# A change to a kernel

A Trainium2 kernel in raw Bass. Each change is traced through the code before it is run; then its result is given, and at the end why.

## The inputs

From the reference program:

~~~python
D_MODEL = 2048
BATCH = 1
SEQ = 256
DEPTH = 2
N_A_LAYERS = DEPTH // 2
N_B_LAYERS = DEPTH - N_A_LAYERS
MEM_LEN = 256
MEM_HEADS = 4
MEM_HEAD_DIM = 128
MEM_WIDTH = MEM_HEADS * MEM_HEAD_DIM
MIX_WIDTH = D_MODEL
POOL_WIDTH = MIX_WIDTH - MEM_WIDTH
POOL_WINDOWS = (2, 4, 8, 16)
N_POOL_GROUPS = len(POOL_WINDOWS)
POOL_GROUP = POOL_WIDTH // N_POOL_GROUPS
DIFF_HEAD_DIM = 64
DIFF_V_DIM = 2 * DIFF_HEAD_DIM
DIFF_HEADS = POOL_WIDTH // DIFF_V_DIM
DIFF_QK_WIDTH = DIFF_HEADS * DIFF_HEAD_DIM
DIFF_V_WIDTH = DIFF_HEADS * DIFF_V_DIM
KV_WIDTH = 2 * DIFF_QK_WIDTH + DIFF_V_WIDTH
ROPE_THETA = 500000.0
ROPE_DIM = DIFF_HEAD_DIM // 4
D_FF = 4 * D_MODEL
Q_BLOCK = 128
EPS = 1e-6
NEG_INF = -1e30
DEPTH_2 = 1
LRU_WIDTH = D_MODEL
LRU_BLOCKS = 16
LRU_BLOCK_DIM = LRU_WIDTH // LRU_BLOCKS
LRU_C = 8.0
CONV_WIDTH = 4
CONV_LEFT = 2
N_HEADS = 16
N_KV_HEADS = 4
HEAD_DIM = 128
GROUP = N_HEADS // N_KV_HEADS
ATTN_WIDTH = N_HEADS * HEAD_DIM
KV_WIDTH_2 = N_KV_HEADS * HEAD_DIM
def setup_inputs(seed=0):
    out = dict(first_inputs(seed))
    for name, value in second_inputs(seed + 1).items():
        if name != "x":
            out[name + "_2"] = value
    return out
def setup_inputs(seed=0):
    import zlib
    import numpy as np
    out = dict(_drawn_inputs(seed))
    spreads = {}
    factors = {'mix_norm': 5.922,
     'mem_norm': 8.0,
     'mem_q_norm': 8.0,
     'mem_k_norm': 8.0,
     'ffn_norm': 3.266,
     'kv_norm': 6.663,
     'k_norm': 8.0,
     'q_norm': 8.0,
     'subln_norm': 63.282,
     'norm_pre_w_2': 10.231,
     'conv_b_2': 16.898,
     'lru_b_r_2': 64.0,
     'lru_b_i_2': 64.0,
     'attn_sink_2': 200.0,
     'norm_post_w_2': 106.059}
    for name, (base, spread) in spreads.items():
        noise = np.random.default_rng([zlib.crc32(name.encode()), seed]).standard_normal(out[name].shape)
        drawn = base * np.exp(spread * noise) if base else spread * noise
        out[name] = __import__('jax').numpy.asarray(drawn.astype(out[name].dtype))
    for name, factor in factors.items():
        out[name] = (out[name] * factor).astype(out[name].dtype)
    return out
~~~

## The kernel

This version passes the check below. Parts that the changes do not touch are left out, as marked.

~~~python
import itertools
import math
from contextlib import ExitStack
import numpy as np
import concourse.bass as bass
from concourse import mybir
P = 128
TOK = 256
TB = TOK // P
D = 2048
NK = D // P
GW = 512
SLAB_K = 2
NSLAB = NK // SLAB_K
# ... lines 15 to 20 left out
POOLW = D - MEMW
WINDOWS = (2, 4, 8, 16)
PG = POOLW // len(WINDOWS)
# ... lines 24 to 30 left out
LB = 16
# ... lines 32 to 34 left out
UTW = TOK + 3
PCOL = {}
_at = 0
for _name, _n in (("mix0", NK), ("mix1", NK), ("ffn0", NK), ("ffn1", NK), ("kv", NK), ("mem0", NK),
# ... lines 39 to 50 left out
class N:
# ... lines 52 to 60 left out
    def v(self):
        return self.base if self.reg is None or self.coef == 0 else self.reg * self.coef + self.base
def at_least_one(n):
    return (n.base if isinstance(n, N) else n) > 0
def at(n):
    v = n.v if isinstance(n, N) else n
    assert not isinstance(v, int) or v > 0
    return v
class Group:
    def __init__(self, w, row, col, src, order=None, pieces=None, fold=None):
        self.w, self.row, self.col, self.src, self.fold = w, row, col, src, fold
        self.order = order or list(range(NSLAB))
        self.pieces = pieces
        self.need = {}
class Schedule:
    def __init__(self):
        self.groups = []
        self.woven = {}
        self.ends = {}
        self.lent = {}
        self.steps = {e: {} for e in ("pe", "act", "dve", "pool")}
        self.tails = 0
# ... lines 83 to 85 left out
        self.info = {}
        self.norms = 0
        self.loops = {}
    def group(self, *a, **k):
        self.groups.append(Group(*a, **k))
        return len(self.groups) - 1
    def at(self, eng, slab, name, *args):
        self.steps[eng].setdefault(slab, []).append((name, args))
    def weave(self, a, b, first):
        order = [(a, k) for k in first[0]] + [(b, k) for k in first[0]]
        for part in first[1:]:
            order += [(a, k) for k in part] + [(b, k) for k in part]
        assert len(order) == 2 * NSLAB
        for i, (g, k) in enumerate(order):
            begins = (g, k) == next(e for e in order if e[0] == g)
            self.woven[NSLAB * a + i] = (g, k, begins, all(e[0] != g for e in order[i + 1:]))
            self.ends[g] = NSLAB * a + i + 1
    def end(self, g):
        return self.ends.get(g, NSLAB * (g + 1))
    def slab_of(self, g, s):
        if NSLAB * g + s in self.woven:
            return self.woven[NSLAB * g + s]
        return g, self.groups[g].order[s], s == 0, s == NSLAB - 1
# ... lines 109 to 112 left out
    def tail(self, slab_pe, slab_split, source, dst, kt, gain=None, lent=None):
        t = self.tails
        self.tails += 1
        if lent is not None and lent != "sd":
            self.lent[lent + 2] = t + 1
        self.at("pe", slab_pe, "tail", t, source, lent)
        self.at("act", slab_split, "tail", t, dst, kt, gain, lent)
        self.at("dve", slab_split, "tail", t, dst, kt, gain, lent)
        return t
    def turned(self, slab_turn, slab_split, source, dst, kt, gain=None, room="u0"):
        t, n = self.tails, self.turns
        self.tails += 1
        self.turns += 1
        self.at("dve", slab_turn, "turn", t, source, room)
        self.at("pool", slab_turn, "shuffle", t, room)
        self.at("act", slab_split, "tail", t, dst, kt, gain, ("turned", n, room))
        self.at("dve", slab_split, "tail", t, dst, kt, gain, ("turned", n, room))
        return t
    def attention(self, j, p):
        for name, off in (("in", 0), ("score", 1), ("pt", 5), ("pv", 6), ("ot", 7)):
            self.at("pe", p + off, "att_" + name, j)
        for name, off in (("qk", 3), ("exp", 4), ("pt", 8), ("hi", 10)):
            self.at("act", p + off, "att_" + name, j)
# ... lines 136 to 145 left out
        for name, at in (("in", p), ("score", score), ("pt", pt)):
            self.at("pe", at, "dif_" + name, i)
        for name, at, *a in (("qk", p + 3), ("exp", score + 4, 0), ("exp", score + 5, 1), ("pt", pt + 3)):
            self.at("act", at, "dif_" + name, i, *a)
        for name, at, a in (("smx", score + 3, 0), ("smx", score + 4, 1), ("prob", score + 5, 0),
                            ("prob", score + 6, 1)):
            self.at("dve", at, "dif_" + name, i, a)
# ... lines 153 to 158 stand in the diff
        self.norms += 1
        self.at("act", square, "norm_square", *what, n)
        for part, s in zip(parts.get(what[0], ("sum", "root", "scale")), slabs, strict=True):
            self.at("dve", s, "norm_" + part, *what, n)
MEMJ, MEM1J = 0, MH // 2
# ... lines 164 to 166 left out
def plan():
    sc = Schedule()
    S = NSLAB
    g0 = sc.group("w_mem_kv0", 0, 0, 1)
    g1 = sc.group("w_mem_kv0", 0, GW, 1)
    for g, (a, b) in enumerate(((-1, -1), (-1, 0), (0, 2), (2, 4))):
        sc.tail(a, b, ("mem", g), 1, 4 * g, "mem0")
        sc.groups[g0].need[2 * g] = [("tail_lo", g + 1)]
# ... lines 175 to 179 left out
    for g, (a, b) in enumerate(((7, 9), (9, 11), (12, 14), (15, 17))):
        sc.tail(a, b, ("x0", g), 0, 4 * g, "mix0")
# ... lines 182 to 185 left out
    sc.groups[q].need[0] = [("tail_lo", sc.tails - 1)]
    sc.groups[q].need[S - 2] = [("tail_lo", sc.tails)]
# ... lines 188 to 204 left out
    for i, p in enumerate((S * us[2] + 5, S * out0, S * out0 + 2, S * out0 + 4)):
        need = us[(PG * (i + 1) - 1) // GW]
        sc.at("pool", 0, "pool_w", i)
        sc.at("pe", p, "pool_mix", i, need)
# ... lines 209 to 212 left out
    def project_out(layer, src, dst, rst_ffn, first_order=None, need=(), woven=None):
        gs = [sc.group(f"w_out{layer}", 0, GW * i, src, order=first_order if i == 0 else None) for i in range(4)]
        if woven:
            sc.weave(gs[0], gs[1], woven)
        for n, wanted in need:
            sc.groups[gs[0] + n // S].need[n % S] = [wanted]
        for i, g in enumerate(gs):
# ... lines 220 to 231 stand in the diff
        sc.tails += 4 * (NCHUNK - 1)
        sc.turns += 3 * (NCHUNK - 1)
        sc.staged += 4 * (NCHUNK - 1)
        c = NCHUNK - 1
        prev = len(sc.groups) - 1
        gs = [prev] + [sc.group(f"w_ff1{layer}", 0, D * c + GW * i, a) for i in range(1, 4)]
        for i, g in enumerate(gs):
            sc.epilogue(g, "relu2", rst, sc.staged, sc.tails)
            if i < 3:
                sc.turned(S * (g + 1) + 1, S * (g + 2) + 1, ("staged", sc.staged), z, 4 * i)
            else:
                sc.tail(S * (g + 1) + 3, S * (g + 1) + 5, ("staged", sc.staged), z, 4 * i)
            sc.staged += 1
        fs = []
# ... lines 246 to 258 stand in the diff
                 (6, ("pool_lo", 4))])
    ffn(0, 2, 0, 1, 3, None)
    def mixed(w, col, fold, pieces=None):
        return sc.group(w, 0, col, 0, pieces=pieces, fold=fold)
    k0 = mixed("w_kv", 0, "kv", True)
    w = S * k0
    q0 = mixed("w_in1", 0, "mix1", True)
    v0 = mixed("w_kv", 2 * QKW, "kv")
    mq = mixed("w_in1", POOLW, "mix1")
    m0 = sc.group("w_mem_kv1", 0, 0, 1)
    m1 = sc.group("w_mem_kv1", 0, GW, 1)
    k1 = mixed("w_kv", 256, "kv", True)
    q1 = mixed("w_in1", 256, "mix1", True)
    k2 = mixed("w_kv", 512, "kv", True)
    q2 = mixed("w_in1", 512, "mix1", True)
# ... lines 274 to 281 stand in the diff
        sc.groups[m0].need[2 * i] = [("tail_lo", sc.tails)]
    sc.info["head_tail"] = sc.tails
    for i, (kg, qg, vg) in enumerate(((k0, q0, v0), (k1, q1, v1), (k2, q2, v2))):
        sc.epilogue(kg, "store2", "kv", 3, 256 * i)
        sc.epilogue(qg, "store2", "u", 3, 256 * i)
        sc.epilogue(vg, "store", "kv", 3, 2 * QKW + GW * i)
# ... lines 288 to 292 left out
    sc.norm(("k", 0, k0), w + 9, slabs(10, 11, 12, 13))
# ... lines 294 to 303 left out
    sc.tail(w + 52, w + 54, ("sub", 0), 1, 0, "subln", lent=m1)
# ... lines 305 to 315 left out
    sc.tail(w + 98, w + 102, ("sub", 1), 1, 4, "subln", lent="sd")
    sc.quad(2, w + 102)
    sc.norm(("sub", 2, None), w + 105, slabs(106, 106, 106))
    sc.tail(w + 105, w + 108, ("sub", 2), 1, 8, "subln", lent="sd")
    project_out(1, 1, 0, 4, need=[(0, ("att_lo", B2J)), (4, ("tail_lo", sc.tails - 2)),
                                  (8, ("tail_lo", sc.tails - 1)), (12, ("tail_lo", sc.tails))],
                woven=((6, 7), (0, 1), (2, 3), (4, 5)))
# ... lines 323 to 330 stand in the diff
        sc.at("dve", S * (g + 1) + 4, "rope2", "u", i, g)
    k = sc.group("w_in_2", 0, 3 * D, 0)
    v = sc.group("w_in_2", 0, 3 * D + GW, 0)
    sc.epilogue(k, "store", "k2", 5, 0, late=True)
    sc.epilogue(v, "store", "v2", 5, 0, late=True)
# ... lines 336 to 338 left out
    for i, g in enumerate(ga):
        sc.epilogue(g, "silu", sc.halves, sc.tails, i, 0, late=True)
        sc.at("pool", S * (g + 1) + 3, "gate_store", i, g)
        sc.halves += 1
    ul = [sc.group("w_in_2", 0, GW * i, 0) for i in range(4)]
# ... lines 344 to 357 stand in the diff
        sc.attention(B2J + j, S * (ga[1] + j) + 4)
    ml = [sc.group("w_in_2", 0, 4 * D + 2 * GW + GW * i, 0) for i in range(8)]
    for i, g in enumerate(ml):
        sc.epilogue(g, "sigm", sc.halves, sc.tails, 4, i, late=True)
        sc.at("pool", S * (g + 1) + 3, "merge_store", i, g)
# ... lines 363 to 375 left out
    for i in range(4):
        a = sc.group("w_proj_a_2", 0, GW * i, 2)
        b = sc.group("w_proj_b_2", 0, GW * i, 1)
        if i == 0:
            sc.groups[a].need[0] = [("lru_lo", LB - 2)]
            sc.groups[a].need[S - 1] = [("lru_lo", LB)]
            sc.groups[b].need[0] = [("att_lo", NJOB)]
# ... lines 383 to 389 stand in the diff
        if i == 0:
            sc.groups[g].need[0] = [("tail_lo", sc.tails - 1)]
            sc.groups[g].need[S - 2] = [("tail_lo", sc.tails)]
        sc.epilogue(g, "last", i)
    return sc
def build(nc, A, out):
    f32, f32r = mybir.dt.float32, mybir.dt.float32r
    ALU, ACT, AX = mybir.AluOpType, mybir.ActivationFunctionType, mybir.AxisListType
    sc = plan()
    S = NSLAB
    GALL = len(sc.groups)
    ctx = ExitStack()
    with ctx:
        place = {}
        def sb(name, cols, dt=f32):
            at = nc.sbuf_base
            place[name] = (at, at + 4 * cols)
            return ctx.enter_context(nc.sbuf_tensor(name, [P, cols], dt))
        def sem(name):
            return ctx.enter_context(nc.semaphore(name))
        raw = sb("raw", RAW * SLAB)
        whi, wlo = sb("whi", RAW * SLAB, f32r), sb("wlo", RAW * SLAB, f32r)
        sets = [(sb("set0_hi", NK * TOK, f32r), sb("set0_lo", NK * TOK, f32r)),
# ... lines 413 to 415 left out
        kv = sb("kv", TB * 2 * POOLW)
# ... lines 417 to 430 left out
        sets.append(tuple(nc.alloc_sbuf_tensor_at(n, [P, NK * TOK], f32r, offset=at[0])
                          for n, at in (("set2_hi", place["x"]), ("set2_lo", place["u"]))))
        poolm = kv[:, 0:8 * TOK]
        mem = kv[:, 8 * TOK:8 * TOK + TB * D]
        pw = kv[:, 8 * TOK:8 * TOK + 2 * PGT * PG]
        ut = kv[:, 0:LB * UTW]
        lw = kv[:, LB * UTW:LB * UTW + 2 * 4 * P]
        ga = kv[:, LB * UTW + 8 * P:LB * UTW + 8 * P + 4 * P]
        addend = kv[:, LB * UTW + 8 * P:LB * UTW + 8 * P + 2 * TOK]
        w = TB * GW
        rooms = {"u0": (u[:, 0:w], u[:, w:2 * w]), "u1": (u[:, 2 * w:3 * w], u[:, 3 * w:4 * w]),
                 "values": (kv[:, 2 * w:3 * w], kv[:, 5 * w:6 * w]), "kv": (kv[:, 4 * w:5 * w], kv[:, 5 * w:6 * w]),
                 "x": (x[:, 2 * w:3 * w], x[:, 3 * w:4 * w])}
        gt = x
        y = kv[:, 0:TB * D]
# ... lines 446 to 461 left out
        tp = ctx.enter_context(nc.psum_tensor("tp", [P, 4 * TOK], f32))
        sd = ctx.enter_context(nc.psum_tensor("sd", [P, 4 * TOK], f32))
        def gain_of(gain, kt):
            c = PCOL.get(gain, 0) + kt
            return head_gain if gain == "subln" else par[:, c:c + 1]
# ... lines 467 to 472 left out
        def quad_bank(i):
            lent = sc.info["pv"][i]
            return tp if lent is None else acc[lent % 2]
        pair_score, pair_prob = (tp, sd), (prob, prob_b)
        def tail_bank(lent):
            if isinstance(lent, tuple):
                return rooms[lent[2]][1].rearrange("p (q n t) -> p n q t", q=4, t=32)
            if lent == "sd":
                return sd
            return tp if lent is None else acc[lent % 2]
        def in_blocks(t):
            return t.rearrange("p (n q t) -> p n q t", q=4, t=32)
# ... lines 485 to 496 left out
        names = ("tail_tp", "tail_hi", "tail_lo", "shuffled", "staged", "x_stat", "rstd_ok", "stage_th",
# ... lines 498 to 511 left out
        sm = {n: sem(n) for n in names}
# ... lines 513 to 520 left out
        def rows_of(s):
            return [(t, slice((s % RAW) * SLAB + GW * t, (s % RAW) * SLAB + GW * (t + 1))) for t in range(SLAB_K)]
# ... lines 523 to 526 left out
        def gout(g):
            g = g if isinstance(g, N) else N(g)
            return out_of[g.base % 2], at(g.half() + 1)
        def headwise(kind, i):
# ... lines 531 to 539 left out
            if kind == "k":
                return [kv[:, 2 * POOLW * b:2 * POOLW * b + 2 * QKW]
                        .rearrange("p (m c) -> p m c", m=2)[:, :, 256 * i:256 * (i + 1)]
                        .rearrange("p m (h d) -> p m h d", d=DK) for b in range(TB)], DK, 1, sm["k_norm"]
            return [kv[:, 2 * POOLW * b + 2 * QKW + GW * i:2 * POOLW * b + 2 * QKW + GW * (i + 1)]
# ... lines 545 to 553 left out
        def loads(g, s):
            per = S // RAW
            pieces = [i for i, info in enumerate(sc.groups) if info.pieces]
# ... lines 557 to 560 left out
        def segments():
            g = 0
            while g < GALL:
# ... lines 564 to 566 left out
                else:
                    yield "group", g, sc.groups[g]
                    g += 1
        def loop_groups(info, c):
            n = info["layer"]
# ... lines 572 to 575 left out
        def ut_tiles(kt, n):
            return ut.rearrange("p (n t) -> p n t", t=UTW)[:, kt:kt + n, 2:2 + TOK]
        def source_ready(eng, src):
# ... lines 579 to 581 left out
            elif kind == "mem1":
                eng.wait_ge(sm["mem2b_in" if src[1] % 2 else "mem2a_in"], at(16 * (src[1] // 2 + 1)))
            elif kind == "sub":
                eng.wait_ge(sm["sub_ok"], at(src[1] + 1))
            elif kind == "x0":
                eng.wait_ge(sm["x_in"], 16)
            elif kind == "x":
                s, n = gout(src[2])
                eng.wait_ge(s, n)
            elif kind == "out":
                s, n = gout(src[1])
                eng.wait_ge(s, n)
            elif kind == "staged":
                eng.wait_ge(sm["staged"], at(src[1] + 1))
        def source_rows(src, b):
# ... lines 597 to 599 left out
            if kind == "sub":
                return kv[:, 2 * POOLW * b + 2 * QKW + GW * src[1]:][:, 0:GW]
# ... lines 602 to 609 left out
        def _(sp):
            def slab(g, s, w, row, col, k, pieces=None):
# ... lines 612 to 617 left out
                if isinstance(rows, int):
# ... lines 619 to 627 left out
                else:
                    c = col.v
                    src = src[:, c:c + GW] if isinstance(c, int) else src[:, bass.ds(c, GW)]
# ... lines 631 to 636 left out
            for kind, g, info in segments():
                if kind == "group":
                    for s in range(S):
# ... lines 640 to 642 left out
                        of = sc.groups[of]
# ... lines 644 to 657 left out
        def _(pool):
# ... lines 659 to 715 left out
                    dma(dst[:, :, k, :], A[w][0, :, n].rearrange("d i j -> i d j"))\
                        .then_inc(sm[f"lw{n % 2}_in"], 16)
            def x_back(a):
                pool.wait_ge(mm, at(S * (a + 1)))
                pool.wait_ge(sm["x_out"], 16)
                dma(x[:], x_dram).then_inc(sm["x_again"], 16)
                dma(gpost, A["post"]).then_inc(sm["post_in"], 16)
            def shuffle(t, room):
                blocks, turned = rooms[room]
                pool.wait_ge(sm["tail_tp"], at(t + 1))
                for q in range(4):
                    for d in range(4):
                        dma(turned[32 * d:32 * (d + 1), 256 * q:256 * (q + 1)],
                            blocks[32 * q:32 * (q + 1), 256 * d:256 * (d + 1)]).then_inc(sm["shuffled"], 16)
            steps = dict(shuffle=shuffle, pool_w=pool_w, mem_again=mem_again, x_spill=x_spill, gate_store=gate_store,
                         gate_load=gate_load, merge_store=merge_store, merge_load=merge_load, lru_w=lru_w,
                         x_back=x_back)
            slabs = sorted(sc.steps["pool"])
            for g, info in list(sc.loops.items()) + [(GALL + 1, None)]:
                while slabs and slabs[0] < S * g:
                    for name, args in sc.steps["pool"][slabs.pop(0)]:
                        steps[name](*args)
                if info:
                    for c, k in itertools.product(range(NCHUNK - 1), range(3)):
                        shuffle(4 * c + info["tail0"] + k, "u0")
        @block.scalar
        def _(act):
            A_ = nc.scalar.activation
            chain = [0]
            def link(ins):
                chain[0] += 1
                ins.then_inc(sm["act_step"], 1)
                act.wait_ge(sm["act_step"], chain[0])
            def hi(g, s, fold=None):
# ... lines 750 to 753 left out
                c = slice((s % RAW) * SLAB, (s % RAW + 1) * SLAB)
                if fold is None:
                    A_(whi[:, c], raw[:, c], ACT.Copy).then_inc(w_hi, 1)
                    return
                for t, c in rows_of(s):
                    ins = A_(whi[:, c], raw[:, c], ACT.Copy, scale=gain_of(fold, SLAB_K * s + t))
                ins.then_inc(w_hi, 1)
            def acc_of(g):
                g = g if isinstance(g, N) else N(g)
                act.wait_ge(mm, at(sc.end(g.base) if g.reg is None else g * S + S))
                return acc[g.base % 2], out_of[g.base % 2]
            def scaled(g, k, dst):
                act.wait_ge(sm["rstd_ok"], at(k + 1))
                a, done = acc_of(g)
                for b in range(TB):
                    ins = A_(dst[b], a[:, GW * b:GW * (b + 1)], ACT.Copy, scale=rstd[k][:, b:b + 1])
# ... lines 770 to 774 left out
            def epi_store(g, where, k, col):
                if where == "u":
                    dst = [u[:, D * b + col:D * b + col + GW] for b in range(TB)]
                elif where == "kv":
                    dst = [kv[:, 2 * POOLW * b + col:2 * POOLW * b + col + GW] for b in range(TB)]
# ... lines 780 to 783 left out
            def epi_store2(g, where, k, col):
                act.wait_ge(sm["rstd_ok"], at(k + 1))
                a, done = acc_of(g)
                for b in range(TB):
                    dst = u[:, D * b:D * b + 2 * QKW] if where == "u" else kv[:, 2 * POOLW * b:2 * POOLW * b + 2 * QKW]
                    dst = dst.rearrange("p (m c) -> p m c", m=2)[:, :, col:col + GW // 2]
                    ins = A_(dst, a[:, GW * b:GW * (b + 1)].rearrange("p (m c) -> p m c", m=2), ACT.Copy,
                             scale=rstd[k][:, b:b + 1])
                ins.then_inc(done, 1)
            def epi_relu2(g, k, q, tails=None):
# ... lines 794 to 797 left out
                for b in range(TB):
                    ins = A_(stage_a[:, GW * b:GW * (b + 1)], a[:, GW * b:GW * (b + 1)], ACT.Relu,
                             scale=rstd[k][:, b:b + 1])
# ... lines 801 to 805 left out
            def epi_tanh(g, n, tails, stored, merged):
# ... lines 807 to 809 left out
                for b in range(TB):
                    ins = A_(stage_a[:, GW * b:GW * (b + 1)], a[:, GW * b:GW * (b + 1)], ACT.Tanh,
                             scale=half_rstd[:, b:b + 1])
                ins.then_inc(sm["stage_th"], 1)
            def epi_last(g, i):
                a, _ = acc_of(g)
                for b in range(TB):
                    ins = A_(qk[:, GW * b:GW * (b + 1)], a[:, GW * b:GW * (b + 1)], ACT.Square,
                             accum_out=fin_ss[:, 4 * b + i:4 * b + i + 1])
                ins.then_inc(sm["ysq_ok"], 1)
            def x_stat(k, i, g=None):
                if g is not None:
                    s, n = gout(g)
                    act.wait_ge(s, n)
                elif k == 0:
# ... lines 825 to 830 left out
                for b in range(TB):
                    ins = A_(qk[:, GW * b:GW * (b + 1)], t[:, D * b + GW * i:D * b + GW * (i + 1)],
                             ACT.Square, accum_out=sumsq[k][:, 4 * b + i:4 * b + i + 1])
                ins.then_inc(sm["x_stat"], 1)
            def norm_square(kind, i, g, n):
                if g is None:
# ... lines 837 to 842 left out
                for b, t in enumerate(views):
                    ins = A_(squares(t, d, b), t, ACT.Square)
                ins.then_inc(sm["norm_square"], 1)
            def tail(t, dst, kt, gain, lent=None):
                t = t if isinstance(t, N) else N(t)
                tp = tail_bank(lent)
                if isinstance(lent, tuple) and dst == "gt":
                    act.wait_ge(sm["x_out"], 16)
                if isinstance(lent, tuple):
                    act.wait_ge(sm["shuffled"], at((lent[1] + 1) * 256))
                else:
                    act.wait_ge(sm["tail_tp"], at(t + 1))
                if isinstance(lent, tuple):
                    if dst == "ut":
                        for j in range(2):
                            o = ut_tiles(kt + j, 1)[:, 0].rearrange("p (b q t) -> p b q t", b=TB, q=4)
                            ins = A_(o, tp[:, TB * j:TB * (j + 1)], ACT.Copy)
                    elif dst == "gt":
                        ins = A_(in_blocks(gt[:, TOK * kt:TOK * (kt + 2)]), tp[:, 0:2 * TB], ACT.Copy)
# ... lines 862 to 870 stand in the diff
                    act.wait_ge(sm["x_out"], 16)
                    ins = A_(gt[:, TOK * kt:TOK * (kt + 2)], tp[:, 0:2 * TOK], ACT.Copy)
                elif gain is None:
                    ins = A_(sets[dst][0][:, TOK * kt:TOK * (kt + 4)], tp[:], ACT.Copy)
                else:
                    for j in range(4):
                        ins = A_(sets[dst][0][:, TOK * (kt + j):TOK * (kt + j + 1)],
                                 tp[:, TOK * j:TOK * (j + 1)], ACT.Copy, scale=gain_of(gain, kt + j))
                ins.then_inc(sm["tail_hi"], 1)
            def mk_t(l):
                act.wait_ge(sm["mk_tp"], at(l + 1))
                A_(mkv[:, 0:4 * TOK], sd[:], ACT.Copy,
                   scale=par[:, PCOL[f"mk{l}"]:PCOL[f"mk{l}"] + 1]).then_inc(sm["mk_t"], 1)
            def att_qk(j):
                act.wait_ge(sm["att_in"], at(j + 1))
                if j < B2J:
                    c = PCOL[f"mq{j // (MH // 2)}"]
                    ins = A_(qk[:, 0:2 * TOK], sd[:, 0:2 * TOK], ACT.Copy, scale=par[:, c:c + 1])
                else:
                    ins = A_(qk[:, 0:3 * TOK], sd[:, 0:3 * TOK], ACT.Copy)
                ins.then_inc(sm["att_qk"], 1)
            def att_exp(j):
                act.wait_ge(sm["att_smx"], at(j + 1))
                _, nmx, den, _ = stats[0]
                if j < B2J:
                    for r in range(4):
                        ins = A_(prob[:, TOK * r:TOK * (r + 1)], sd[:, TOK * r:TOK * (r + 1)], ACT.Exp,
                                 bias=nmx[:, r:r + 1], scale=query_scales(j)[:, r // 2, r % 2:r % 2 + 1],
# ... lines 899 to 901 left out
                A_(esink, esink, ACT.Exp)
                for r in range(4):
                    pr = prob[:, TOK * r:TOK * (r + 1)]
                    ins = A_(pr, pr, ACT.Exp, bias=nmx[:, r:r + 1], accum_out=den[:, r:r + 1])
                ins.then_inc(sm["att_exp"], 1)
            def att_pt(j):
                act.wait_ge(sm["att_pt"], at(j + 1))
                A_(qk[:], sd[:], ACT.Copy).then_inc(sm["att_ptc"], 1)
            def dif_qk(i):
# ... lines 911 to 913 left out
                for m in range(2):
                    c = slice(2 * TOK * m, 2 * TOK * (m + 1))
                    ins = A_(qk[:, c], sd[:, c], ACT.Copy, scale=hgain[:, m:m + 1])
                ins.then_inc(sm["dif_qk"], 1)
            def dif_exp(i, hh):
                act.wait_ge(sm["dif_smx"], 2 * i + hh + 1)
                _, nmx, den, _ = stats[hh]
                for r in range(4):
                    pr = causal(pair_prob[hh], r)
                    ins = A_(pr, pr, ACT.Exp, bias=nmx[:, r:r + 1], scale=pair_scales(i, hh)[:, r // 2, r % 2:r % 2 + 1],
                             accum_out=den[:, r:r + 1])
                ins.then_inc(sm["dif_exp"], 1)
            def dif_pt(i):
                act.wait_ge(sm["dif_pt"], i + 1)
                A_(pair_t(i)[:, :, 0:3 * P], two(tp, 2 * TOK)[:, :, 0:3 * P], ACT.Copy).then_inc(sm["dif_ptc"], 1)
            def dif_out(i):
                act.wait_ge(sm["dif_pv"], i + 1)
                o = tokens(kv, 2 * QKW + GW * i, GW, 2 * POOLW)
                A_(o.rearrange("p b (h d) -> p h b d", d=DV),
                   quad_bank(i)[:].rearrange("p (h b d) -> p h b d", h=4, b=TB), ACT.Copy).then_inc(sm["dif_o"], 1)
            def att_dst(j):
                return NK - MH + 2 * (j % 2) if j < B2J else 2 * (j - B2J)
            def att_hi(j):
                act.wait_ge(sm["att_ot"], at(j + 1))
                kt = att_dst(j)
                A_(sets[1][0][:, TOK * kt:TOK * (kt + 2)], sd[:, 0:2 * TOK], ACT.Copy).then_inc(sm["att_hi"], 1)
            def pool_mid(i):
                act.wait_ge(sm["pool_mix"], at(i + 1))
                A_(qk[:, 0:PGT * TOK], sd[:, 0:PGT * TOK], ACT.Copy).then_inc(sm["pool_mid"], 1)
            def pool_hi(i):
                act.wait_ge(sm["pool_mm"], at(i + 1))
                for t in range(PGT):
                    kt = PGT * i + t
                    c = PCOL["pscale"] + kt
                    ins = A_(sets[1][0][:, TOK * kt:TOK * (kt + 1)], sd[:, TOK * t:TOK * (t + 1)], ACT.Copy,
                             scale=par[:, c:c + 1])
                ins.then_inc(sm["pool_hi"], 1)
            def gates(n):
# ... lines 952 to 955 left out
                for d in range(2):
                    for k in range(2):
                        c = (2 + k) * 2 * LB + LB * d + n
                        o = (2 * k + d) * TOK
                        ins = A_(prob[:, o:o + TOK], sd[:, (2 * d + k) * TOK:(2 * d + k + 1) * TOK],
                                 ACT.Tanh, bias=lruc[:, c:c + 1], scale=0.5)
                link(ins)
                for d in range(2):
                    th = prob[:, d * TOK:(d + 1) * TOK]
                    c, m = LB * d + n, 2 * LB + LB * d + n
                    A_(qk[:, d * TOK:(d + 1) * TOK], th, ACT.Exp,
                       bias=lruc[:, m:m + 1], scale=lruc[:, m:m + 1])
                    ins = A_(qk[:, (2 + d) * TOK:(3 + d) * TOK], th, ACT.Tanh,
                             bias=lruc[:, c:c + 1], scale=lruc[:, c:c + 1])
                ins.then_inc(sm["gates_ok"], 1)
            def root(n):
                act.wait_ge(sm["lru_sq"], n + 1)
                A_(addend, addend, ACT.Sqrt, scale=0.25).then_inc(sm["lru_root"], 1)
            def lru_hi(n):
                act.wait_ge(sm["lru_ok"], at(n + 1))
                A_(sets[2][0][:, TOK * n:TOK * (n + 1)], scan[:, 0:TOK], ACT.Copy).then_inc(sm["lru_hi"], 1)
            def lambda_exps():
                act.wait_ge(sm["lamx_ok"], 1)
                A_(lamv[:, 2:4], lamv[:, 0:2], ACT.Exp).then_inc(sm["lame_ok"], 1)
                A_(lruc[:, 6 * LB:8 * LB], lruc[:, 0:2 * LB], ACT.Exp, scale=-1.0).then_inc(sm["lexp_ok"], 1)
            steps = dict(lambda_exps=lambda_exps, norm_square=norm_square, epi_memk=epi_memk, epi_memv=epi_memv,
                         epi_store=epi_store, epi_store2=epi_store2,
                         epi_relu2=epi_relu2, epi_stage=epi_stage, epi_silu=epi_tanh, epi_sigm=epi_tanh,
                         epi_last=epi_last, x_stat=x_stat, tail=tail, mk_t=mk_t, att_qk=att_qk,
# ... lines 985 to 998 left out
            for kind, g, info in segments():
# ... lines 1000 to 1003 left out
                else:
                    with act.Fori(0, NCHUNK - 1) as c:
                        cc = N(0, 1, c)
                        for k in range(8):
                            for s in range(S):
                                hi(cc * 8 + (g + k), s)
                                q = cc * 4 + (info["staged0"] + k)
                                t = cc * 4 + (info["tail0"] + k)
                                if s == 1 and 1 <= k < 4:
                                    n = cc * 3 + (info["turn0"] + k - 1)
                                    tail(cc * 4 + (info["tail0"] + k - 1), info["z"], 4 * (k - 1), None, ("turned", n, "u0"))
                                if s == 1 and k < 4:
                                    epi_relu2(cc * 8 + (g + k - 1), info["rst"], q, t)
                                if s == 5 and k == 3:
                                    tail(t, info["z"], 4 * k, None)
            run(S * GALL + 1)
        @block.vector
        def _(dve):
            V = nc.vector
            chain = [0]
            def link(ins):
                chain[0] += 1
                ins.then_inc(sm["dve_step"], 1)
                dve.wait_ge(sm["dve_step"], chain[0])
            def lo(g, s, fold=None):
                dve.wait_ge(w_hi, at(g * S + (s + 1)))
                if fold is not None:
                    for t, c in rows_of(s):
                        ins = V.scalar_tensor_tensor(out=wlo[:, c], in0=raw[:, c], scalar=gain_of(fold, SLAB_K * s + t),
                                                     in1=whi[:, c].bitcast(f32), op0=ALU.mult, op1=ALU.subtract)
                    ins.then_inc(w_lo, 1)
                    return
                c = slice((s % RAW) * SLAB, (s % RAW + 1) * SLAB)
                V.tensor_tensor(wlo[:, c], raw[:, c], whi[:, c].bitcast(f32), ALU.subtract).then_inc(w_lo, 1)
            def acc_of(g):
                g = g if isinstance(g, N) else N(g)
                dve.wait_ge(mm, at(sc.end(g.base) if g.reg is None else g * S + S))
# ... lines 1041 to 1069 left out
            def epi_silu(g, n, tails, stored, merged):
# ... lines 1071 to 1074 left out
                for b in range(TB):
                    c = slice(GW * b, GW * (b + 1))
# ... lines 1077 to 1100 left out
            def tail(t, dst, kt, gain, lent=None):
                t = t if isinstance(t, N) else N(t)
                tp = tail_bank(lent)
                dve.wait_ge(sm["tail_hi"], at(t + 1))
                if isinstance(lent, tuple) and dst == "ut":
                    for j in (2, 3):
                        o = ut_tiles(kt + j, 1)[:, 0].rearrange("p (b q t) -> p b q t", b=TB, q=4)
                        ins = V.tensor_copy(o, tp[:, TB * j:TB * (j + 1)])
                    ins.then_inc(sm["tail_lo"], 1)
                    return
                if isinstance(lent, tuple) and dst == "gt":
                    V.tensor_copy(in_blocks(gt[:, TOK * (kt + 2):TOK * (kt + 4)]), tp[:, 2 * TB:4 * TB])\
                        .then_inc(sm["tail_lo"], 1)
                    return
                if dst == "ut":
                    V.tensor_copy(ut_tiles(kt + 2, 2), tp[:, 2 * TOK:4 * TOK].rearrange("p (n t) -> p n t", n=2))\
                        .then_inc(sm["tail_lo"], 1)
                    return
                if dst == "gt":
                    V.tensor_copy(gt[:, TOK * (kt + 2):TOK * (kt + 4)], tp[:, 2 * TOK:4 * TOK])\
# ... lines 1121 to 1135 stand in the diff
                else:
                    for j in range(4):
                        c = slice(TOK * (kt + j), TOK * (kt + j + 1))
                        ins = V.scalar_tensor_tensor(out=l[:, c], in0=tp[:, TOK * j:TOK * (j + 1)],
                                                     scalar=gain_of(gain, kt + j), in1=h[:, c].bitcast(f32),
                                                     op0=ALU.mult, op1=ALU.subtract)
                ins.then_inc(sm["tail_lo"], 1)
            def turn(t, source, room):
                source_ready(dve, source)
                if room == "x":
                    dve.wait_ge(sm["x_out"], 16)
                for b in range(TB):
                    o = rooms[room][0].rearrange("p (d m b t) -> p b m d t", d=4, m=4, b=TB)[:, b]
# ... lines 1149 to 1165 left out
            def norm_root(kind, i, g, n):
# ... lines 1167 to 1172 left out
                elif kind == "mq":
                    V.tensor_scalar(to, to, d ** -0.5, None, ALU.mult).then_inc(told, 1)
                    dve.wait_ge(told, i + 1)
            def norm_scale(kind, i, g, n):
# ... lines 1177 to 1180 left out
                if table is None:
# ... lines 1182 to 1200 left out
            def rope(views, half, tables):
# ... lines 1202 to 1215 left out
                for b, t in enumerate(views):
                    V.tensor_tensor(t[..., 0:half], tmp[4 * b], tmp[4 * b + 1], ALU.subtract)
# ... lines 1218 to 1228 left out
            def att_smx(j):
# ... lines 1230 to 1253 left out
                link(V.tensor_tensor(esink.rearrange("p (h b) -> p h b", b=TB), sk,
                                     mx.rearrange("p (h b) -> p h b", b=TB), ALU.subtract))
# ... lines 1256 to 1312 left out
            def att_lo(j):
                dve.wait_ge(sm["att_hi"], at(j + 1))
                kt = NK - MH + 2 * (j % 2) if j < B2J else 2 * (j - B2J)
                c = slice(TOK * kt, TOK * (kt + 2))
                h, l = sets[1]
                V.tensor_tensor(l[:, c], sd[:, 0:2 * TOK], h[:, c].bitcast(f32), ALU.subtract)\
                    .then_inc(sm["att_lo"], 1)
            def pool_lo(i):
                dve.wait_ge(sm["pool_hi"], at(i + 1))
                h, l = sets[1]
                for t in range(PGT):
                    kt = PGT * i + t
                    c = slice(TOK * kt, TOK * (kt + 1))
                    p = PCOL["pscale"] + kt
                    ins = V.scalar_tensor_tensor(out=l[:, c], in0=sd[:, TOK * t:TOK * (t + 1)],
                                                 scalar=par[:, p:p + 1], in1=h[:, c].bitcast(f32),
                                                 op0=ALU.mult, op1=ALU.subtract)
                ins.then_inc(sm["pool_lo"], 1)
            def lru_const():
                pad = ut.rearrange("p (n t) -> p n t", t=UTW)
                V.memset(pad[:, :, 0:2], 0.0)
                V.memset(pad[:, :, UTW - 1:UTW], 0.0).then_inc(sm["ut_pad"], 1)
            def conv(n):
                dve.wait_ge(sm["tail_hi"], at(sc.info["ut"] + n // 4 + 1))
                dve.wait_ge(sm["tail_lo"], sc.info["ut"] + n // 4 + 1)
# ... lines 1338 to 1344 left out
                link(V.tensor_scalar(xh, ut[:, base:base + TOK], par[:, pc:pc + 1],
                                     par[:, PCOL["convb"] + n:PCOL["convb"] + n + 1], ALU.mult, ALU.add))
                for k in range(1, 4):
                    ins = V.scalar_tensor_tensor(out=xh, in0=ut[:, base + k:base + k + TOK],
# ... lines 1349 to 1353 left out
            def lru_square(n):
# ... lines 1355 to 1361 left out
                for d in range(2):
                    c = slice((2 + d) * TOK, (3 + d) * TOK)
# ... lines 1364 to 1367 left out
            def lru(n):
# ... lines 1369 to 1374 left out
                V.tensor_tensor(scan[:, 0:TOK], scan[:, 0:TOK], gt[:, TOK * n:TOK * (n + 1)], ALU.mult)\
                    .then_inc(sm["lru_ok"], 1)
            def lru_lo(n):
                dve.wait_ge(sm["lru_hi"], at(n + 1))
                h, l = sets[2]
                c = slice(TOK * n, TOK * (n + 1))
                V.tensor_tensor(l[:, c], scan[:, 0:TOK], h[:, c].bitcast(f32), ALU.subtract)\
# ... lines 1382 to 1398 left out
            def lambda_done():
                dve.wait_ge(sm["lame_ok"], 1)
                link(V.tensor_tensor(lamv[:, 2:3], lamv[:, 3:4], lamv[:, 2:3], ALU.subtract))
# ... lines 1402 to 1436 left out
            steps = dict(lambda_sums=lambda_sums, lambda_done=lambda_done, softplus=softplus,
                         epi_add=epi_add, epi_relu2=epi_relu2, epi_stage=None, epi_silu=epi_silu,
                         epi_sigm=epi_sigm, epi_proj_a=epi_proj_a, epi_proj_b=epi_proj_b, x_rstd=x_rstd,
                         tail=tail, turn=turn, norm_sum=norm_sum, norm_root=norm_root, norm_scale=norm_scale,
# ... lines 1441 to 1452 left out
            for kind, g, info in segments():
# ... lines 1454 to 1457 left out
                else:
                    with dve.Fori(0, NCHUNK - 1) as c:
                        cc = N(0, 1, c)
                        for k in range(8):
                            for s in range(S):
                                lo(cc * 8 + (g + k), s)
                                q = cc * 4 + (info["staged0"] + k)
                                t = cc * 4 + (info["tail0"] + k)
                                if s == 1 and 1 <= k < 4:
                                    tail(cc * 4 + (info["tail0"] + k - 1), info["z"], 4 * (k - 1), None, ("turned", None, "u0"))
                                if s == 1 and k < 4:
                                    epi_relu2(cc * 8 + (g + k - 1), info["rst"], q, t)
                                if s == 1 and k < 3:
                                    turn(t, ("staged", q), "u0")
                                if s == 5 and k == 3:
                                    tail(t, info["z"], 4 * k, None)
# ... lines 1474 to 1482 left out
            for i in range(2 * TB):
                b, c = i // 2, slice(D // 2 * i, D // 2 * (i + 1))
# ... lines 1485 to 1487 left out
        def _(pe):
            T = nc.tensor
            def slab(g, s, of, k, src, begins, ends):
                pe.wait_ge(w_lo, at(g * S + (s + 1)))
                a = acc[of.base % 2]
                if begins:
                    if of.base >= 2:
                        pe.wait_ge(out_of[of.base % 2], at(of.half()))
                    if of.reg is None and of.base in sc.lent:
                        pe.wait_ge(sm["tail_lo"], sc.lent[of.base])
                h, l = sets[src]
                for t in range(SLAB_K):
                    kt = k * SLAB_K + t
                    c = slice((s % RAW) * SLAB + GW * t, (s % RAW) * SLAB + GW * (t + 1))
                    for b in range(TB):
                        tok = slice(TOK * kt + P * b, TOK * kt + P * (b + 1))
                        first, last = begins and t == 0, ends and t == SLAB_K - 1
# ... lines 1505 to 1509 left out
            def tail(t, src, lent=None):
                t = t if isinstance(t, N) else N(t)
                tp = tail_bank(lent)
                source_ready(pe, src)
                if lent == "sd":
                    pe.wait_ge(sm["dif_smx"], 2 * NPAIR)
                elif lent is not None:
                    pe.wait_ge(*gout(lent))
                if at_least_one(t):
                    pe.wait_ge(sm["tail_lo"], at(t))
                for j in range(4):
                    for b in range(TB):
                        o = TOK * j + P * b
                        ins = T.transpose(tp[:, o:o + P], source_tile(src, j, b), ident)
                ins.then_inc(sm["tail_tp"], 1)
# ... lines 1525 to 1598 left out
            def dif_score(i):
                pe.wait_ge(sm["dif_qk"], i + 1)
                if i == 0:
                    pe.wait_ge(sm["tail_lo"], sc.info["head_tail"])
# ... lines 1603 to 1683 left out
            for kind, g, info in segments():
# ... lines 1685 to 1691 left out
                else:
                    with pe.Fori(0, NCHUNK - 1) as c:
                        cc = N(0, 1, c)
                        for k, (w, r, col, src) in enumerate(loop_groups(info, cc)):
                            for s in range(S):
                                if k == 3 and s in (0, S - 4, S - 2):
                                    ready = info["tail0"] + {0: 2, S - 4: 3, S - 2: 4}[s]
                                    pe.wait_ge(sm["tail_lo"], at(cc * 4 + ready))
# ... lines 1700 to 1721 left out
        src, dst = tok[:, None], tok[None, :]
# ... lines 1723 to 1731 left out
            "kv": tiles(inputs["kv_norm"]), "mem0": tiles(inputs["mem_norm"][0]),
# ... lines 1733 to 1763 left out
~~~

## The check

Each version is built for the chip and then run in the instruction-level simulator with its race detector on. The run must end, and the outputs must be finite and agree with the reference within bounds. A version can fail by a data race, a semaphore race, a deadlock, NaN or inf, wrong values, a read of memory that it has not written, or a refusal by the build. The simulator fills memory that was never written with NaN and refuses most reads of bytes that still belong to an earlier tile.

## Change 1, to the kernel above

~~~diff
--- before.py
+++ after.py
@@ -153,6 +153,9 @@
     def quad(self, i, p):
         self.at("pe", p, "dif_pv", i)
         self.at("act", p + 3, "dif_out", i)
+    def fed_late(self, g):
+        for k, left in ((0, 2), (NSLAB - 4, 1), (NSLAB - 2, 0)):
+            self.groups[g].need[k] = [("tail_lo", self.tails - left)]
     def norm(self, what, square, slabs):
         parts = {"q": ("sum", "root", "rope"), "k": ("sum", "root", "scale", "rope"), "mq": ("sum", "root")}
         n = self.norms
@@ -220,12 +223,14 @@
             e = sc.end(g)
             sc.epilogue(g, "add", GW * i)
             sc.at("act", e + 1, "x_stat", rst_ffn, i, g)
-            sc.tail(e + 3, e + 5, ("x", i, g), dst, 4 * i, f"ffn{layer}")
+            if i < 3:
+                sc.turned(e + 1, e + 9, ("x", i, g), dst, 4 * i, f"ffn{layer}", room=f"u{i % 2}")
+            else:
+                sc.tail(e + 3, e + 5, ("x", i, g), dst, 4 * i, f"ffn{layer}")
         sc.at("dve", S * (gs[3] + 1) + 2, "x_rstd", rst_ffn)
     def ffn(layer, rst, a, z, next_rst, next_gain):
         first = sc.group(f"w_ff1{layer}", 0, 0, a)
-        sc.groups[first].need[0] = [("tail_lo", sc.tails - 1)]
-        sc.groups[first].need[S - 2] = [("tail_lo", sc.tails)]
+        sc.fed_late(first)
         sc.loops[first + 1] = dict(layer=layer, tail0=sc.tails, staged0=sc.staged, turn0=sc.turns, rst=rst, a=a, z=z)
         for _ in range(8 * (NCHUNK - 1)):
             sc.group(None, 0, 0, a)
@@ -246,13 +251,15 @@
         for i in range(4):
             g = sc.group(f"w_ff2{layer}", D * c, GW * i, z)
             if i == 0:
-                for k, left in ((0, 2), (S - 4, 1), (S - 2, 0)):
-                    sc.groups[g].need[k] = [("tail_lo", sc.tails - left)]
+                sc.fed_late(g)
             sc.epilogue(g, "add", GW * i)
             sc.at("act", S * (g + 1) + 1, "x_stat", next_rst, i, g)
             fs.append(g)
         for i, g in enumerate(fs):
-            sc.tail(S * (g + 1) + 3, S * (g + 1) + 5, ("x", i, g), a, 4 * i, next_gain)
+            if i < 3:
+                sc.turned(S * (g + 1) + 1, S * (g + 2) + 1, ("x", i, g), a, 4 * i, next_gain)
+            else:
+                sc.tail(S * (g + 1) + 3, S * (g + 1) + 5, ("x", i, g), a, 4 * i, next_gain)
         sc.at("dve", S * (fs[3] + 1) + 2, "x_rstd", next_rst)
     project_out(0, 1, 0, 2, [6, 7, 0, 1, 2, 3, 4, 5],
                 [(0, ("att_lo", MEMJ + 2)), (2, ("pool_lo", 1)), (3, ("pool_lo", 2)), (5, ("pool_lo", 3)),
@@ -274,8 +281,7 @@
     v1 = mixed("w_kv", 2 * QKW + GW, "kv")
     v2 = mixed("w_kv", 2 * QKW + 2 * GW, "kv")
     sc.info.update(mem=(g0, m0), v=(v0, v1, v2), pv=(None, v1, None))
-    sc.groups[k0].need[0] = [("tail_lo", sc.tails - 1)]
-    sc.groups[k0].need[S - 2] = [("tail_lo", sc.tails)]
+    sc.fed_late(k0)
     for i in range(4):
         sc.at("pool", w + i, "mem_again", i, sc.tails)
         sc.tail(w + 3 + 5 * i, w + 6 + 5 * i, ("mem1", i), 1, 4 * i, "mem1")
@@ -323,8 +329,7 @@
     sc.groups[v2 + 1].need[0].append(("dif_o", 2))
     ffn(1, 4, 0, 1, 5, "pre")
     qs = [sc.group("w_in_2", 0, 2 * D + GW * i, 0) for i in range(4)]
-    sc.groups[qs[0]].need[0] = [("tail_lo", sc.tails - 1)]
-    sc.groups[qs[0]].need[S - 2] = [("tail_lo", sc.tails)]
+    sc.fed_late(qs[0])
     sc.at("pool", S * (qs[0] + 1) + 6, "x_spill", sc.tails)
     for i, g in enumerate(qs):
         sc.epilogue(g, "store", "u", 5, GW * i, late=True)
@@ -344,14 +349,11 @@
     sc.info["ut"] = sc.tails
     for i, g in enumerate(ul):
         sc.epilogue(g, "stage", sc.tails, late=True)
-        sc.turned(S * (g + 1) + 4, S * (g + 1) + 12, ("out", g), "ut", 4 * i, room="x")
+        sc.tail(S * (g + 1) + 4, S * (g + 1) + 7, ("out", g), "ut", 4 * i)
     gl = [sc.group("w_in_2", 0, D + GW * i, 0) for i in range(4)]
     for i, g in enumerate(gl):
         sc.epilogue(g, "silu", sc.halves, sc.tails, 4, 0, late=True)
-        if i < 3:
-            sc.turned(S * (g + 1) + 4, S * (g + 1) + 12, ("out", g), "gt", 4 * i, room="x")
-        else:
-            sc.tail(S * (g + 1) + 4, S * (g + 1) + 7, ("out", g), "gt", 4 * i)
+        sc.tail(S * (g + 1) + 4, S * (g + 1) + 7, ("out", g), "gt", 4 * i)
         sc.halves += 1
     for j in range(H2 // 2):
         sc.at("pool", S * (ga[1] + j) + 3, "gate_load", j)
@@ -383,7 +385,10 @@
         sc.at("pool", S * a + (4 if i == 0 else 3), "merge_load", i, a)
         sc.epilogue(a, "proj_a", i)
         sc.epilogue(b, "proj_b", sc.tails)
-        sc.tail(S * (b + 1) + 3, S * (b + 1) + 5, ("out", b), 0, 4 * i)
+        if i < 3:
+            sc.turned(S * (b + 1) + 1, S * (b + 2) + 1, ("out", b), 0, 4 * i, room="kv")
+        else:
+            sc.tail(S * (b + 1) + 3, S * (b + 1) + 5, ("out", b), 0, 4 * i)
     sc.at("pool", S * (b + 1) + 1, "x_back", a)
     for i in range(4):
         g = sc.group("w_out_2", 0, GW * i, 0)
@@ -862,9 +867,11 @@
                     elif gain is None:
                         ins = A_(in_blocks(sets[dst][0][:, TOK * kt:TOK * (kt + 4)]), tp, ACT.Copy)
                     else:
+                        z = rooms[lent[2]][1].rearrange("p (q n c) -> p n q c", q=4, n=4)
                         for j in range(4):
-                            ins = A_(in_blocks(sets[dst][0][:, TOK * (kt + j):TOK * (kt + j + 1)]),
-                                     tp[:, TB * j:TB * (j + 1)], ACT.Copy, scale=gain_of(gain, kt + j))
+                            ins = A_(z[:, j], z[:, j], ACT.Copy, scale=gain_of(gain, kt + j))
+                        link(ins)
+                        ins = A_(in_blocks(sets[dst][0][:, TOK * kt:TOK * (kt + 4)]), tp, ACT.Copy)
                 elif dst == "ut":
                     ins = A_(ut_tiles(kt, 2), tp[:, 0:2 * TOK].rearrange("p (n t) -> p n t", n=2), ACT.Copy)
                 elif dst == "gt":
@@ -1121,15 +1128,9 @@
                         .then_inc(sm["tail_lo"], 1)
                     return
                 h, l = sets[dst]
-                if isinstance(lent, tuple) and gain is None:
+                if isinstance(lent, tuple):
                     c = slice(TOK * kt, TOK * (kt + 4))
                     ins = V.tensor_tensor(in_blocks(l[:, c]), tp, in_blocks(h[:, c]).bitcast(f32), ALU.subtract)
-                elif isinstance(lent, tuple):
-                    for j in range(4):
-                        c = slice(TOK * (kt + j), TOK * (kt + j + 1))
-                        ins = V.scalar_tensor_tensor(out=in_blocks(l[:, c]), in0=tp[:, TB * j:TB * (j + 1)],
-                                                     scalar=gain_of(gain, kt + j), in1=in_blocks(h[:, c]).bitcast(f32),
-                                                     op0=ALU.mult, op1=ALU.subtract)
                 elif gain is None:
                     c = slice(TOK * kt, TOK * (kt + 4))
                     ins = V.tensor_tensor(l[:, c], tp[:], h[:, c].bitcast(f32), ALU.subtract)
~~~

### Trace

1. The diff in order.
   - `fed_late` is added. It sets need[0], need[4], need[6] to `tail_lo` at tails-2, -1, 0.
   - `project_out`: tails 0 to 2 become `turned(e+1, e+9, room=f"u{i % 2}")`. This touches `u`, `tail_tp`, `shuffled`, `tail_hi` and `tail_lo`.
   - `ffn`: uses `fed_late`, and its closing tails 0 to 2 become turned in "u0" with `next_gain`.
   - `k0` and `qs[0]` use `fed_late`.
   - `ul` and `gl` return to PE tails.
   - Projection tails 0 to 2 become turned in room "kv".
   - Act tail: a turned tail with a gain scales the room in place, calls `link`, then copies to hi.
   - DVE tail: a turned tail always subtracts hi.

2. Does `fed_late` let a slab read an unwritten operand? With four tails T..T+3, tails-2 = T+2 means tails 0 and 1 are complete. They cover kt 0..7, which is slabs 0..3. T+3 at slab 4 covers kt 8..11, and T+4 at slab 6 covers kt 12..15. The counts match. The split of tail 2 is at S*(last+1)+1 and that of tail 3 at +5, before PE slabs 4 and 6 of the next group. This closes.

3. Is the gain view right? The room is 1024 columns. `tail_bank` has q=4, n=8, t=32, while `z` has q=4, n=4, c=64, so `z[:, j]` covers n = 2j and 2j+1, which is k-tile j for both token blocks. The scalar is `gain_of(gain, kt + j)`, as in the removed line. `link(ins)` waits on `act_step` before the copy reads the room. DVE reads the same scaled room after `tail_hi`, and Act writes it before that increment. The loop passes gain None, so the static `chain` count is not advanced inside `Fori`. Operands are SBUF fp32, legal for ScalarE.

4. Is `u` free in layer 0? The last `pool_mix` is at S*out0+4, and out0 needs `pool_lo` 4 at its slab 6. The first turn is at S*(out0+1)+1 and waits through `source_ready` for the finished add. The readers of `u` have passed.

5. Unwoven turns, ends e, e+8, e+16. Turn 0 is at e+1, its split at e+9, turn 1 at e+9. In the DVE list of slab e+9, tail 0 is appended before turn 1. Tail 0 waits `tail_hi`, which Act posts after `shuffled >= (n+1)*256`. So all 16 DMAs of shuffle n have landed before turn 1 posts `tail_tp` for shuffle n+1. Layer 0 and both FFN closings have this chain. The PE tail 3 waits `tail_lo >= t`, which also orders `tail_tp`.

6. Room "kv" is columns 4096..6143. `ut` ends at 16*259 = 4144, and `lw` and `addend` follow it. The first projection group needs `lru_lo` LB before its last slab, so the LRU readers are over before the turn at S*(b+1)+1. Successive b groups are 16 slabs apart, and each split is 8 after its turn, so the chain of step 5 holds. `y` spans 0..4095 and is disjoint.

7. The returned `ul` and `gl` tails use `tp`. PE waits `tail_lo >= t`, and the hi write to `gt` keeps `act.wait_ge(sm["x_out"], 16)`. Conv waits on `tail_hi` and `tail_lo` of its tail. No printed dependency is lost.

8. Layer 1 `project_out` is woven, with parts (6,7),(0,1),(2,3),(4,5). Let B = S*gs[0]. Group a occupies positions 0,1,4,5,8,9,12,13, so its end is B+14. Group b ends at B+16. Group 2 ends at B+24, group 3 at B+32. Turns are at B+15, B+17, B+25; splits at B+23, B+25, B+33. Unlike step 5, turn 1 comes before split 0.

9. Does turn 1 block DVE? Its printed opening is `source_ready(dve, source)` and the x-room wait only; neither waits for tail 0. Its room is u1, so it does not overwrite the u0 source of shuffle 0. Turn 2 reuses u0 at B+25, after split 0 at B+23. The data rooms are disjoint where needed, and no deadlock follows from these lines.

10. What orders the two shuffles? Shuffle issues sixteen DMAs, each `.then_inc(sm["shuffled"], 16)`, and its only wait is `pool.wait_ge(sm["tail_tp"], at(t + 1))`. With n earlier turns, shuffle 0 raises the count from 256n to 256(n+1), and shuffle 1 to 256(n+2). Turn 1 posts `tail_tp` at B+17 without depending on the Act wait at B+23. Pool may therefore issue shuffle 1 while shuffle 0 is in flight.

11. Is the Act wait for tail 0 still exact? It is `shuffled >= 256(n+1)`. Suppose 15 DMAs of shuffle 0 have landed (240) and one DMA of shuffle 1 completes (16): the sum is 256, with one 32-row block of u0 still missing. The Trainium skill, "DMA: Bandwidth & Descriptors", states that two DMAs in flight sharing one semaphore can satisfy a wait before the earlier one has landed, and that one queue does not order them. Act would then scale and copy a block whose DMA is unfinished.

12. Could another edge hold Pool back? The DVE weight-low work at B+17 needs only `w_hi` near that slab, which precedes Act's B+23. The add of group b supplies turn 1 and depends on matmuls ending at B+16, not on tail 0. The left-out body of `turn` could hold a wait, but one on tail 0's completion would block DVE ahead of its own tail. The printed lines show no wait on `shuffled` other than Act's.

13. Forecast: the arithmetic, gains and ordinary turned chains hold. The woven pair in layer 1 lets increments of two shuffles meet a single `shuffled` threshold, and the unordered read of u0 follows from that same wait. A semaphore race is the likelier first report, ahead of a data race; the hidden part of `turn` leaves some doubt.

Verdict before the run: it fails with a semaphore race (chance of passing: 27 in 100).

### Result

The version failed with a semaphore race.

~~~text
SemaphoreRace: Activation (I-5074) waits for semaphore $112 shuffled >= 4864, which can be met by Pool (I-2815) (incremented it to 4624), Pool (I-2816) (incremented it to 4640), Pool (I-2817) (incremented it to 4656), Pool (I-2818) (incremented it to 4672), Pool (I-2819) (incremented it to 4688), Pool (I-2820) (incremented it to 4704), Pool (I-2821) (incremented it to 4720), Pool (I-2822) (incremented it to 4736), Pool (I-2823) (incremented it to 4752), Pool (I-2824) (incremented it to 4768), Pool (I-2825) (incremented it to 4784), Pool (I-2826) (incremented it to 4800), Pool (I-2827) (incremented it to 4816), Pool (I-2828) (incremented it to 4832), Pool (I-2829) (incremented it to 4848), Pool (I-2830) (incremented it to 4864) and also by Pool (I-2832) (incremented it to 4880), Pool (I-2833) (incremented it to 4896), Pool (I-2834) (incremented it to 4912), Pool (I-2835) (incremented it t
~~~

## Trying a fix

Steps 10 and 11 found this. With n = 18, I-5074 waits for 4864 = 19 × 256; I-2815 to I-2830 are shuffle 0, I-2832 onward shuffle 1, cut at I-2835. Pool must finish each shuffle before the next; `shuffle` itself covers every pair without holding DVE.

~~~diff
--- before.py
+++ after.py
@@ -726,6 +726,10 @@
                 dma(x[:], x_dram).then_inc(sm["x_again"], 16)
                 dma(gpost, A["post"]).then_inc(sm["post_in"], 16)
+            shuffles = [0]
             def shuffle(t, room):
                 blocks, turned = rooms[room]
+                if shuffles[0]:
+                    pool.wait_ge(sm["shuffled"], 256 * shuffles[0])
+                shuffles[0] += 1
                 pool.wait_ge(sm["tail_tp"], at(t + 1))
                 for q in range(4):
~~~

Pool's new wait puts shuffle 1's increments after all that I-5074 counts, so 4864 means shuffle 0 has landed. The count is static: Pool unrolls its loop and emits shuffles in turn order. The DMAs it waits for are already issued, so no cycle arises. The likeliest remaining failure is a room overlap or a left-out dependency that this first fault hid; the printed orders give no sign of one. Chance of passing: 84 in 100.

The patched version passed the check.

The run confirms the cause and the static count; the patched version was not run on a chip. The patch cures the fault, giving up the overlap of the woven pair's shuffles. For pairs that DVE already orders the wait is redundant. "Pool must finish each shuffle before the next" is too strong: ordering turn 1 after the first split on DVE, or one semaphore per room, are other places to mend.

## Why change 1 failed

For a wait for at least a count, an uncounted increment is safe when it is ordered after the wait or after the counted increments; shuffle 1's increments, each as large as a counted one, were ordered after neither, and the simulator's semaphore check reports that. Before the change, in the printed schedule, each split stood no later than the next turn's slab, ahead of it on DVE, and the woven groups used PE tails. A chip could go wrong as well: by the Trainium skill's DMA page such a wait can pass before the earlier DMAs have fully landed, so ScalarE could read stale parts of the room.

The trace in hindsight. The forecast was right. Steps 8, 10 and 11 decided it and hold. Step 12 left doubt about the unprinted body of `turn`; the first run settles that nothing there orders the two shuffles. The unordered read of u0 that step 13 names is the same fault, and Pool's new wait on `shuffled` closes it.

To carry over. When steps that increment one counting semaphore are added to a schedule or moved in it, check that each batch of increments is ordered after the wait on the previous batch or after the increments which that wait counts, because the order of the old steps in one engine's program may have been all that kept them apart.
